# A change to a kernel

A Trainium2 kernel in raw Bass. Each change is traced through the code before it is run; then its result is given, and at the end why.

## The inputs

From the reference program:

~~~python
D_MODEL = 1024
BATCH = 1
SEQ = 512
DEPTH = 2
N_MIXERS = 2
RMS_EPS = 1e-6
NEG_INF = -1e30
A_HEADS = 16
A_KV_HEADS = 4
A_HEAD_DIM = D_MODEL // A_HEADS
A_WINDOW = 128
A_BLOCK = 128
A_IN = (A_HEADS + 2 * A_KV_HEADS) * A_HEAD_DIM
B_HEADS = 8
B_HEAD_DIM = D_MODEL // B_HEADS
B_CONV = 4
B_CHUNK = 64
B_IN = 4 * D_MODEL + 4 * B_HEADS
N_GROUPS = 4
EXPERTS_PER_GROUP = 8
N_EXPERTS = N_GROUPS * EXPERTS_PER_GROUP
TOP_K = 2
D_EXPERT = D_MODEL // 4
kernel_name = "hybrid_swa_gdn_hmoe_encoder"
_drawn_inputs = setup_inputs
def setup_inputs(seed: int = 0) -> dict:
    key = jax.random.key(seed)
    ks = jax.random.split(key, 24)
    n_a = (DEPTH + 1) // 2
    n_b = DEPTH // 2
    f32 = jnp.float32
    def nrm(k, shape, fan_in):
        return jax.random.normal(k, shape, f32) * fan_in ** -0.5
    def gain(k, shape):
        return 1.0 + 0.02 * jax.random.normal(k, shape, f32)
    dt = jnp.exp(jax.random.uniform(ks[12], (n_b, 2, B_HEADS), f32, math.log(1e-3), math.log(1e-1)))
    return {
        "x": jax.random.normal(ks[0], (BATCH, SEQ, D_MODEL), f32),
        "norm_mix": gain(ks[1], (DEPTH, D_MODEL)),
        "norm_ffn": gain(ks[2], (DEPTH, D_MODEL)),
        "attn_w_in": nrm(ks[3], (n_a, D_MODEL, A_IN), D_MODEL),
        "attn_q_gain": gain(ks[4], (n_a, A_HEAD_DIM)),
        "attn_k_gain": gain(ks[5], (n_a, A_HEAD_DIM)),
        "attn_sink": 0.5 * jax.random.normal(ks[6], (n_a, A_HEADS), f32),
        "attn_w_out": nrm(ks[7], (n_a, A_HEADS * A_HEAD_DIM, D_MODEL), A_HEADS * A_HEAD_DIM),
        "gdn_w_in": nrm(ks[8], (n_b, D_MODEL, B_IN), D_MODEL),
        "gdn_conv": nrm(ks[9], (n_b, B_CONV, 3 * D_MODEL), B_CONV),
        "gdn_a_log": jnp.log(jax.random.uniform(ks[10], (n_b, 2, B_HEADS), f32, 1.0, 16.0)),
        "gdn_dt_bias": dt + jnp.log(-jnp.expm1(-dt)),
        "gdn_o_gain": gain(ks[11], (n_b, B_HEAD_DIM)),
        "gdn_w_out": nrm(ks[13], (n_b, D_MODEL, D_MODEL), D_MODEL),
        "moe_w_group": nrm(ks[14], (DEPTH, D_MODEL, N_GROUPS), D_MODEL),
        "moe_b_group": 0.01 * jax.random.normal(ks[15], (DEPTH, N_GROUPS), f32),
        "moe_w_expert": nrm(ks[16], (DEPTH, D_MODEL, N_EXPERTS), D_MODEL),
        "moe_b_expert": 0.01 * jax.random.normal(ks[17], (DEPTH, N_EXPERTS), f32),
        "moe_w_gate": nrm(ks[18], (DEPTH, N_EXPERTS, D_MODEL, D_EXPERT), D_MODEL),
        "moe_w_up": nrm(ks[19], (DEPTH, N_EXPERTS, D_MODEL, D_EXPERT), D_MODEL),
        "moe_w_down": nrm(ks[20], (DEPTH, N_EXPERTS, D_EXPERT, D_MODEL), D_EXPERT),
    }
def setup_inputs(seed=0):
    import zlib
    import numpy as np
    out = dict(_drawn_inputs(seed))
    spreads = {}
    factors = {'attn_k_gain': 2.669, 'gdn_o_gain': 2.962, 'moe_b_group': 2.872, 'attn_sink': 3.303}
    for name, (base, spread) in spreads.items():
        noise = np.random.default_rng([zlib.crc32(name.encode()), seed]).standard_normal(out[name].shape)
        drawn = base * np.exp(spread * noise) if base else spread * noise
        out[name] = __import__('jax').numpy.asarray(drawn.astype(out[name].dtype))
    for name, factor in factors.items():
        out[name] = (out[name] * factor).astype(out[name].dtype)
    return out
~~~

## The kernel

This version passes the check below. Parts that the changes do not touch are left out, as marked.

~~~python
import numpy as np
import concourse.bass as bass
from concourse import mybir
from concourse.alu_op_type import AluOpType as ALU
from contextlib import ExitStack
F32 = mybir.dt.float32
F32R = mybir.dt.float32r
I32 = mybir.dt.int32
ACT = mybir.ActivationFunctionType
AX = mybir.AxisListType.X
P = 128
D = 1024
SEQ = 512
TT = SEQ // P
KC = D // P
EPS = 1e-6
PANEL = 512
A_HEADS, A_KV, A_DH = 16, 4, 64
# ... lines 19 to 22 left out
B_HEADS, B_DK = 8, 128
B_IN = 4 * D + 4 * B_HEADS
GROUPS, PER_GROUP = 4, 8
EXPERTS = GROUPS * PER_GROUP
F = D // 4
FC = F // P
SLOTS = 64
HALF = D // 2
PASSES = -(-SEQ // SLOTS)
ROWS = PASSES * SLOTS
# ... lines 33 to 38 stand in the diff
    ctx = ExitStack()
    with ctx:
        def sb(name, shape, dt=F32):
            return ctx.enter_context(nc.sbuf_tensor(name, shape, dt))
        def sem(name):
            return ctx.enter_context(nc.semaphore(name))
        def dram(name, shape):
            return nc.dram_tensor(name, shape, F32, kind="Internal").ap()
# ... lines 47 to 52 stand in the diff
        ht_r, gain_r, ring_r, arena_r = [sb(n + "_r", shape, F32R) for n, shape in SHARED]
        x = sb("x", [P, TT, D])
        hn = sb("hn", [P, TT, D])
# ... lines 56 to 62 left out
        bank = [ctx.enter_context(nc.psum_tensor(f"bank{i}", [P, PANEL], F32)) for i in range(8)]
        def cut(at, *shape):
            size = int(np.prod(shape))
            view = arena[:, at:at + size]
            if len(shape) == 2:
                view = view.rearrange("p (a b) -> p a b", a=shape[0])
            if len(shape) == 3:
                view = view.rearrange("p (a b c) -> p a b c", a=shape[0], b=shape[1])
            return view
        def flat_view(v):
            return v.rearrange("p a b -> p (a b)")
        class Layout:
            def __init__(self):
                self.at = 0
            def take(self, *shape):
                view = cut(self.at, *shape)
# ... lines 79 to 87 stand in the diff
        PAIR = 2 * KC * PANEL
        flat_ring = [v[:, :, :].rearrange("p r n -> p (r n)") for v in (ring, ring_r)]
        Q_AT = 17408 - 4096
        gain2 = arena[:, 17408:18432]
        SPLIT = (0, 1, 3, 4)
        def panel(n, high=False, rounded=False):
            at = n % 2 * PAIR + (KC * PANEL if high else 0)
            return flat_ring[rounded][:, at:at + KC * PANEL].rearrange("p (c n) -> p c n", c=KC)
# ... lines 96 to 112 left out
        panel_high, panel_low = sem("panel_high"), {"dve": sem("panel_low_dve"), "pool": sem("panel_low_pool")}
# ... lines 114 to 151 left out
        GU = 2 * KC * F
        ARENA_SLOT = 8960
# ... lines 154 to 167 stand in the diff
            return dn_home[slot].rearrange("p (m n) -> p m n", m=FC)
        def nth_use(of, l, e):
            return l * of.count(of[e]) + of[:e].count(of[e]) + 1
        def user_before(of, e):
            return max((k for k in range(e) if of[k] == of[e]), default=None)
        const_in = sem("const_in")
        CONSTS_IN, GDN_CONSTS_IN = 16 * 13, 16 * 25
        x_in = [sem(f"rows_in{t}") for t in range(TT)]
        gain_in = [sem("gain_mix_in"), sem("gain_ffn_in")]
        consts = sem("consts")
        ln = {n: sem(f"norm_{n}") for n in ("squared", "mean", "root", "rows")}
        tp = {n: sem(f"turn_{n}") for n in ("turned", "act", "dve")}
        TPN = [0, 2, 3, 5]
        chain = {e: sem(f"{e}_chain") for e in ("dve", "act", "pool")}
        table_in = [sem(f"table_in{l}") for l in range(2)]
# ... lines 183 to 191 left out
            def step(self, ins):
                self.wait(self.mark(ins))
        def square_rows(act, t):
            act.activation(hn[:, t, :], x[:, t, :], ACT.Square,
                           accum_out=norm_s[:, 0, t:t + 1]).then_inc(ln["squared"], 1)
        def norm_root(pool, k, t):
            pool.wait_ge(ln["mean"], TT * k + t + 1)
            pool.tensor_tensor(norm_s[:, 2, t:t + 1], norm_s[:, 1, t:t + 1], mhalf[:, 0:1],
                               ALU.pow).then_inc(ln["root"], 1)
        gains = [gain[:, 0, :], gain[:, 1, :], gain2, gain[:, 0, :]]
        def norm_dve(dve, k, t):
            if t == 0:
                dve.wait_ge(gain_in[k % 2], 16 * (1 + k // 2))
            dve.wait_ge(ln["squared"], TT * k + t + 1)
            dve.tensor_scalar(norm_s[:, 1, t:t + 1], norm_s[:, 0, t:t + 1], 1.0 / D, EPS,
                              ALU.mult, ALU.add).then_inc(ln["mean"], 1)
            dve.wait_ge(ln["root"], TT * k + t + 1)
            dve.scalar_tensor_tensor(out=hn[:, t, :], in0=x[:, t, :], scalar=norm_s[:, 2, t:t + 1],
                                     in1=gains[k], op0=ALU.mult, op1=ALU.mult
                                     ).then_inc(ln["rows"], 1)
        def turn_pe(pe, k, t):
            for half in range(2):
                if t >= 2:
                    pe.wait_ge(tp["dve" if half or k in SPLIT else "act"], TT * k + t - 1)
# ... lines 216 to 218 left out
                last.then_inc(tp["turned"], 1)
        def turn_act(act, k, t):
            if k in SPLIT:
                for half in range(2):
                    act.wait_ge(tp["turned"], 2 * TT * k + 2 * t + 1 + half)
                    last = act.copy(ht_high(k, half)[:, :, t * P:(t + 1) * P],
                                    bank[4 + (2 * t + half) % 4][:, :].rearrange("p (c n) -> p c n", c=4))
                last.then_inc(tp["act"], 1)
                return
            act.wait_ge(tp["turned"], 2 * TT * k + 2 * t + 1)
            act.copy(ht[:, 0:4, t * P:(t + 1) * P],
                     bank[4 + (2 * t) % 4][:, :].rearrange("p (c n) -> p c n", c=4)
                     ).then_inc(tp["act"], 1)
        def turn_dve(dve, k, t):
            if k in SPLIT:
                dve.wait_ge(tp["act"], TT * k + t + 1)
# ... lines 235 to 238 left out
                last.then_inc(tp["dve"], 1)
                return
            dve.wait_ge(tp["turned"], 2 * TT * k + 2 * t + 2)
            dve.tensor_copy(ht[:, 4:8, t * P:(t + 1) * P],
                            bank[4 + (2 * t + 1) % 4][:, :].rearrange("p (c n) -> p c n", c=4)
                            ).then_inc(tp["dve"], 1)
        def turned(eng, k, t):
# ... lines 246 to 251 stand in the diff
                    u = TT * half + t
                    if not half:
                        turned(pe, tpk, t)
                    else:
                        pe.wait_ge(x_half, 2 * TT * k + u - 3)
                    for c in range(KC):
# ... lines 258 to 262 left out
                    if k and u == 0:
                        pe.wait_ge(g["ready"], TT)
                        turn_pe(pe, 4, TT - 1)
                    if half and t:
                        pe.wait_ge(ln["rows"], TT * (2 * k + 1) + t)
# ... lines 268 to 271 left out
            pe.wait_ge(ln["rows"], TT * (2 * k + 1) + TT)
            turn_routed(pe, k, tpk + 1, TT - 1)
            route_pe(pe, k, tpk + 1, TT - 1)
        def turn_routed(pe, l, k, t):
            if t >= 2:
                pe.wait_ge(s["logits"], TT * l + t - 1)
# ... lines 278 to 280 left out
        def route_pe(pe, l, k, t):
# ... lines 282 to 287 left out
            last.then_inc(s["routed"], 1)
        def route_dve(dve, l, t):
            dve.wait_ge(s["routed"], TT * l + t + 1)
            dve.tensor_tensor(logits[:, t, :], route_bank(t)[:, 0:GROUPS + EXPERTS], router_b[:, l, :], ALU.add
                              ).then_inc(s["logits"], 1)
        x_half = sem("x_half")
        def project_back_dve(dve, k, tpk):
            for half in range(2):
                for t in range(TT):
# ... lines 297 to 299 left out
                    dve.tensor_tensor(dst, dst, bank[u % 4][:, :], ALU.add).then_inc(x_half, 1)
# ... lines 301 to 309 left out
        def project_back_act(act, k, tpk):
            for t in range(TT):
                act.wait_ge(x_half, 2 * TT * k + TT + t + 1)
# ... lines 313 to 322 left out
        al.at = at_raw
# ... lines 324 to 337 left out
        a = {n: sem("a_" + n) for n in (
# ... lines 339 to 342 left out
        UNITS_A, PAIRS_A = TT * A_HEADS, A_HEADS // 2
# ... lines 344 to 357 left out
        def attention_pe(pe):
# ... lines 359 to 372 left out
            for i in range(2):
                for t in range(TT):
                    project(i, t)
                    if i == 0 and t < 2:
                        pe.wait_ge(ln["rows"], t + 3)
# ... lines 378 to 423 left out
        def turn_qk(pe, m):
# ... lines 425 to 429 left out
            for t in range(TT):
                src = k_two[:, t, m, :] if m < 4 else hn[:, t, (m - 4) * P:(m - 3) * P]
# ... lines 432 to 481 left out
        def attention_dve(dve, o):
            o.step(dve.scalar_tensor_tensor(out=dist, in0=dist, scalar=-1.0, in1=dist, op0=ALU.mult, op1=ALU.max))
            unit = 0
            def finish(hp):
# ... lines 486 to 491 left out
                dve.tensor_tensor(hn[:, :, hp * P:(hp + 1) * P].rearrange("p n (e d) -> p n e d", e=2),
                                  bank[5 + hp % 2][:, :].rearrange("p (n e d) -> p n e d", n=TT, e=2),
                                  by_block(row_sum[:, 2, g]).unsqueeze(3).to_broadcast([P, TT, 2, A_DH]),
                                  ALU.mult).then_inc(a["heads"], 1)
            def squares(i, t):
                    j, u = IN_ORDER[i], 4 * i + t
                    heads = 4 if j == 2 else 8
                    dve.wait_ge(a["squares"], u + 1)
                    o.wait(o.mark(dve.tensor_reduce(head_ss[:, u, 0, 0:heads],
                                      square[:, u % 2, 0:heads * A_DH].rearrange("p (h d) -> p h d", d=A_DH),
                                      AX, ALU.add)))
                    dve.tensor_scalar(head_ss[:, u, 1, 0:heads], head_ss[:, u, 0, 0:heads], 1.0 / A_DH, EPS,
                                      ALU.mult, ALU.add).then_inc(a["sums"], 1)
# ... lines 505 to 584 left out
        def attention_pool(pool):
            def root(u):
                heads = 4 if u < 4 else 8
                pool.wait_ge(a["sums"], u + 1)
# ... lines 589 to 598 left out
                    root(6 + h)
        DIRS, LEVELS = 2, 7
# ... lines 601 to 607 stand in the diff
        incl = cut(MASKS_AT + 4 * P, DIRS, P)
        below = cut(MASKS_AT + 6 * P, P)
        differ = cut(0, P)
        differ_s = cut(P, HB)
        incl_s = cut(2 * P, DIRS, HB)
        at_least = cut(D, TOP + 1, HB)
        bits = cut(2 * D, 2 * P).bitcast(I32).rearrange("p (w n) -> p w n", w=2)
        odd = cut(2 * D + 2 * P, LEVELS)
# ... lines 616 to 662 left out
        ml.at = 4 * D
# ... lines 664 to 669 left out
        at_y = ml.at
        y_out = ml.take(RING, HALF)
        y_in = [cut(2 * D * t, 2, D) for t in range(TT)]
        ml.at = 2 * D * TT
        logits = ml.take(TT, GROUPS + EXPERTS)
        oh_g = ml.take(TT, GROUPS)
        oh = ml.take(2, TT, EXPERTS)
# ... lines 677 to 686 left out
        most_f = ml.take(1)
        late_f = ml.take(2)
# ... lines 689 to 694 stand in the diff
        nobody = sb("nobody", [P, EXPERTS * ROWS * 2 // P])
        pos_i = sb("pos_i", [P, 2, TT], I32)
        idx_i = sb("idx_i", [P, 2, EXPERTS], I32)
        idx_st = sb("idx_st", [P, 1, 2], I32)
        most_i = sb("most_i", [P, 1], I32)
# ... lines 700 to 706 stand in the diff
        s = {n: sem("moe_" + n) for n in PER}
# ... lines 708 to 720 stand in the diff
            pool.iota(base, [[ROWS, EXPERTS]], base=0, channel_multiplier=0,
                      allow_small_or_imprecise_dtypes=True)
            for k in range(2):
                pool.iota(payload[:, :, 2 * k], [[P, TT]], base=0, channel_multiplier=1,
                          allow_small_or_imprecise_dtypes=True)
                pool.iota(payload[:, :, 2 * k + 1], [[2 * P, TT]], base=2 * k * SEQ, channel_multiplier=2,
# ... lines 727 to 737 left out
            if l == 0:
                pool.wait_ge(masks_made, PAIRS_A + 1)
            else:
                pool.wait_ge(g["ready"], TT)
            for i in range(AHEAD // 2):
                last = pool.memset(xg[:, i, :], 0.0)
            last.then_inc(s["pool_c"], 1)
        def rows_of(e):
            at = SLOTS * (e % 2)
            return xg[at:at + SLOTS, e % AHEAD // 2, :]
        def moe_pool(pool, l, o):
            for t in range(TT):
                norm_root(pool, 2 * l + 1, t)
                pool.wait_ge(ln["rows"], TT * (2 * l + 1) + t + 1)
                pool.dma_start(h_rows[l][t * P:(t + 1) * P, :], hn[:, t, :]).then_inc(s["stored"], 16)
            pool.wait_ge(s["pool_c"], 1 + l * PER["pool_c"])
# ... lines 754 to 760 stand in the diff
                    in_offset=bass.IndirectOffsetOnAxis(ap=idx_i[0:SLOTS, 0, e:e + 1], axis=0),
                    bounds_check=SEQ - 1, oob_is_err=False).then_inc(xg_full[e % AHEAD], 16)
            def scatter(e):
                pool.wait_ge(s["y_copied"], e + 1 + l * PER["y_copied"])
                pool.indirect_dma_start(
# ... lines 766 to 776 stand in the diff
                               ).then_inc(table_in[l], 16)
                pool.wait_ge(s["pos"], 1 + l * PER["pos"])
# ... lines 779 to 787 left out
            def late(e, j, after):
# ... lines 789 to 795 left out
                pool.indirect_dma_start(
                    out=xg[0:SLOTS, 0, :], out_offset=None, in_=h_rows[l],
                    in_offset=bass.IndirectOffsetOnAxis(ap=idx_st[0:SLOTS, 0, 0:1], axis=0),
                    bounds_check=SEQ - 1, oob_is_err=False).then_inc(late_dma[l], 16)
                after("y_copied")
                pool.indirect_dma_start(
                    out=y_rows[l], out_offset=bass.IndirectOffsetOnAxis(ap=idx_st[:, 0, 1:2], axis=0),
                    in_=y_out[:, 0, :], in_offset=None,
                    bounds_check=4 * SEQ - 1, oob_is_err=False).then_inc(late_dma[l], 16)
# ... lines 805 to 809 left out
        def late_passes(eng, l, ready, one_pass):
            eng.wait_ge(s["most"], 1 + l)
            most = eng.value_load(most_i[0:1, 0:1], min_val=0, max_val=SEQ)
            with eng.If(most > SLOTS):
# ... lines 814 to 818 left out
                with eng.Fori(0, EXPERTS) as e:
                    with eng.Fori(1, PASSES) as j:
                        k = e * (PASSES - 1) + j - 1
                        def after(step=None, dma=None, weights=False):
# ... lines 823 to 829 left out
                            eng.wait_ge(s["most"], 1 + l)
# ... lines 831 to 835 left out
        def moe_pe(pe, l):
            pe.wait_ge(s["onehots"], 1 + l * PER["onehots"])
# ... lines 838 to 847 left out
            for n in range(2 * TT):
                pe.wait_ge(s["placed"], n + 1 + l * PER["placed"])
# ... lines 850 to 852 left out
            def turn_rows(e):
                at = slice(SLOTS * (e % 2), SLOTS * (e % 2 + 1))
                for c in range(KC):
                    last = pe.transpose(bank[0][:, c * SLOTS:(c + 1) * SLOTS],
                                        rows_of(e)[:, c::KC], ident[at, at])
                return last
            def gate_and_up(i, slot):
                w = gate_up(slot)
                for c in range(KC):
                    for m in range(FC):
                        last = pe.matmul(bank[1][m * SLOTS:(m + 1) * SLOTS, 0:2 * P].rearrange("p (w n) -> p w n", w=2),
                                         xgt[:, i, c * SLOTS:(c + 1) * SLOTS], w[:, :, c, m::FC],
                                         start=c == 0, stop=c == KC - 1)
                return last
            def down_rows(i, slot):
                d = down(slot)
                for m in range(FC):
                    for half in range(2):
                        last = pe.matmul(bank[3][half * SLOTS:(half + 1) * SLOTS, :],
                                         hidden_t[:, i, m * SLOTS:(m + 1) * SLOTS],
# ... lines 873 to 883 stand in the diff
                pe.wait_ge(s["hid_t"], e + 1 + l * PER["hid_t"])
                if e:
                    pe.wait_ge(s["y_copied"], e + l * PER["y_copied"])
# ... lines 887 to 894 stand in the diff
                    turn(e + 1)
                if e:
                    project_down(e - 1)
                pe.wait_ge(s["hidden"], e + 1 + l * PER["hidden"])
                if e:
                    pe.wait_ge(s["hid_t"], e + l * PER["hid_t"])
                pe.transpose(bank[2][:, 0:P], hidden[:, e % RING, :], ident[:, :]).then_inc(s["hid_turned"], 1)
            def late(e, j, after):
                after(dma=3)
                turn_rows(0).then_inc(late_step[l], 1)
                after("copied")
                after(weights=True)
                gate_and_up(0, GU_LATE).then_inc(late_step[l], 1)
# ... lines 908 to 916 left out
        def moe_act(act, l):
            act.wait_ge(s["dve"], 1 + l * PER["dve"])
            act.activation(g_exp, g_exp, ACT.Exp).then_inc(s["exp_g"], 1)
            act.wait_ge(s["dve"], 2 + l * PER["dve"])
            act.activation(stat[:, 6, :], stat[:, 5, :], ACT.Exp).then_inc(s["exp_e"], 1)
            act.wait_ge(s["idx"], 1 + l * PER["idx"])
            def take(e):
                act.wait_ge(s["turned"], e + 1 + l * PER["turned"])
                act.copy(xgt[:, e % RING, :], bank[0][:, :]).then_inc(s["xgt"], 1)
            take(0)
            for e in range(EXPERTS):
                act.wait_ge(s["up"], e + 1 + l * PER["up"])
                if e or l:
                    act.wait_ge(s["hidden"], e + l * PER["hidden"])
# ... lines 931 to 939 left out
        def moe_dve(dve, l, o):
# ... lines 941 to 950 left out
            dve.wait_ge(s["pool_c"], 1 + l * PER["pool_c"])
            dve.wait_ge(s["logits"], TT * (l + 1))
# ... lines 953 to 963 left out
            dve.tensor_tensor(oh_sum, oh[:, 0], oh[:, 1], ALU.add).then_inc(s["onehots"], 1)
# ... lines 965 to 970 left out
            dve.wait_ge(s["ranks"], 1 + l * PER["ranks"])
            found = bank[1][:, 0:TT * EXPERTS].rearrange("p (t n) -> p t n", t=TT)
            for k in range(2):
                last = dve.tensor_tensor(masked[:, k], found, oh[:, k], ALU.mult)
            o.step(last)
            o.step(dve.tensor_reduce(rank_f.rearrange("p k t -> p (k t)"), masked.rearrange("p k t e -> p (k t) e"),
                                     AX, ALU.add))
            for k in range(2):
# ... lines 979 to 984 stand in the diff
            for w in range(2):
                last = dve.tensor_scalar(idx_i[:, w, :], bank[2][:, w * EXPERTS:(w + 1) * EXPERTS],
                                         first_of[:, w:w + 1], None, ALU.add)
            last.then_inc(s["idx"], 1)
            for k in range(2):
                last = dve.tensor_tensor(masked[:, k], oh[:, k], base.unsqueeze(1).to_broadcast([P, TT, EXPERTS]),
# ... lines 991 to 996 left out
            dve.wait_ge(s["exp_g"], 1 + l * PER["exp_g"])
            dve.wait_ge(s["exp_e"], 1 + l * PER["exp_e"])
# ... lines 999 to 1003 left out
            def take_y(e):
                dve.wait_ge(s["y_sum"], e + 1 + l * PER["y_sum"])
# ... lines 1006 to 1008 left out
            for e in range(EXPERTS):
                dve.wait_ge(s["silu"], e + 1 + l * PER["silu"])
# ... lines 1011 to 1014 left out
                dve.wait_ge(s["hid_turned"], e + 1 + l * PER["hid_turned"])
                dve.tensor_copy(hidden_t[:, e % RING, :], bank[2][:, 0:P]).then_inc(s["hid_t"], 1)
            take_y(EXPERTS - 1)
            def late(e, j, after):
                after(dma=2)
                dve.tensor_copy(idx_st[0:SLOTS, 0, :], late_f[0:SLOTS, :]).then_inc(late_step[l], 1)
                dve.tensor_scalar(idx_st[SLOTS:P, 0, :], late_f[SLOTS:P, :], 1.0, None, ALU.add
# ... lines 1022 to 1024 left out
                after("hid_turned")
                dve.tensor_copy(hidden_t[:, 0, :], bank[2][:, 0:P]).then_inc(late_step[l], 1)
                after("y")
# ... lines 1028 to 1033 stand in the diff
                                            op0=ALU.mult, op1=ALU.add))
        def combine_second(dve, t):
            dve.scalar_tensor_tensor(out=x[:, t, :], in0=y_in[t][:, 1, :],
# ... lines 1037 to 1042 stand in the diff
                    for c in (slice(0, D),) if (k, t) != (1, TT - 1) else (slice(0, HALF), slice(HALF, D)):
                        last = dve.scalar_tensor_tensor(out=x[:, t, c], in0=y_in[t][:, k, c],
                                                        scalar=stat[:, 10 + k, t:t + 1], in1=x[:, t, c],
# ... lines 1046 to 1050 left out
        def send_out(sp):
            for i in range(RING):
                sp.wait_ge(y_stored[i], 16 * slot_uses(2, i))
            for k in range(2):
                for t in range(TT):
                    r0 = k * SEQ + t * P
                    sp.dma_start(y_in[t][:, k, :], y_rows[1].rearrange("(r h) n -> r (h n)", h=2)[r0:r0 + P, :]
                                 ).then_inc(y_sent[TT * k + t], 16)
# ... lines 1059 to 1072 left out
        def rows(w):
            return w.rearrange("(p c) n -> p c n", c=KC)
        HH, HALVES = 4, B_HEADS // 4
        CONV = 4
        CHANNELS = 3 * D // P
        gl = Layout()
        q_tr = gl.take(HH, SEQ)
        k_tr = gl.take(HH, SEQ)
        k_tok = gl.take(HH, TT, P)
        v_tok2 = gl.take(HH, TT, P)
        z_gate = cut(0, TT, D)
        ab_parts = arena_r[:, 12800:12800 + 2 * KC * 4 * B_HEADS].rearrange("p (w c n) -> p w c n", w=2, c=KC)
        state = gl.take(DIRS, HH * P)
        at0 = gl.at
        lm, lt_side = [[gl.take(HH, HB) for _ in range(2)] for _ in range(2)]
# ... lines 1088 to 1094 stand in the diff
        st_of = [[sides_of(v, part) for v in st_buf] for part in range(2)]
        r_one = [r_odd, [sides_of(v, 1) for v in r_even]]
        def r_of(p, l):
# ... lines 1098 to 1112 left out
        conv_l.at = at0
        conv_acc = conv_l.take(2, SEQ)
        silu_out = conv_l.take(2, SEQ)
        sq = conv_l.take(SEQ)
        q_tok = conv_l.take(2, TT, P)
        assert conv_l.at <= gl.at
# ... lines 1119 to 1124 stand in the diff
        o_ss = gl.take(3, TT, B_HEADS)
        conv_w = gl.take(CONV * CHANNELS)
        g_rows = sb("g_rows", [P, 2 * DIRS * B_HEADS])
        o_gain = sb("o_gain", [P, KC])
        conv_rows = sb("conv_rows", [CONV * CHANNELS, P])
        ab_w = sb("ab_w", [P, KC, 4 * B_HEADS])
        NB = DIRS * B_HEADS
        g = {n: sem("gdn_" + n) for n in (
# ... lines 1133 to 1138 left out
        g.update(taps=a["qk_copied"], osq=a["squares"], oss=a["unit"], ors=a["roots"])
# ... lines 1140 to 1169 left out
        def loads_gdn(sp):
            sp.dma_start(ab_w[:, :, :], rows(ap["gdn_w_in"][0])[:, :, 4 * D:]).then_inc(const_in, 16)
# ... lines 1172 to 1175 left out
            for h in range(B_HEADS):
                sp.dma_start(o_gain[h * P // B_HEADS:(h + 1) * P // B_HEADS, :],
                          ap["gdn_o_gain"].rearrange("a (q c) -> (a q) c", c=KC)).then_inc(const_in, 16)
# ... lines 1179 to 1197 left out
        def gdn_pe(pe):
# ... lines 1199 to 1203 left out
            for hf in range(HALVES):
                for U, _, w, h, V in UNITS[12 * hf:12 * hf + 12]:
# ... lines 1206 to 1211 left out
                    unit_sum(pe, U, slice(0 if U >= 4 else SEQ // 2, SEQ)).then_inc(g["proj"], 1)
# ... lines 1213 to 1240 left out
            for half in range(2):
                for t in range(TT):
# ... lines 1243 to 1251 left out
                    if half and t:
                        pe.wait_ge(g["ready"], t)
# ... lines 1254 to 1286 left out
        def to_channels_pe(pe, unit):
# ... lines 1288 to 1295 left out
            src = k_tok[:, h] if w else q_tok[:, U % 2]
# ... lines 1297 to 1690 left out
        def gdn_dve(dve, o):
# ... lines 1692 to 1736 left out
            for t in range(TT):
                dve.wait_ge(g["zs"], TT + t + 1)
                dve.tensor_tensor(hn[:, t, :], hn[:, t, :], z_gate[:, t, :], ALU.mult).then_inc(g["ready"], 1)
# ... lines 1740 to 1749 left out
        def tokens_dve(dve, o, unit):
            U, hf, w, h, V = unit
            src = bank[4 + U % 2][:, :].rearrange("p (t n) -> p t n", t=TT)
            if V is None:
                dve.wait_ge(g["ta"], U + 1)
                dve.tensor_copy(v_tok2[:, h], src).then_inc(g["tok"], 1)
# ... lines 1756 to 1880 left out
        def load_panel(sp, n, src, freed=None):
            if freed:
                sp.wait_ge(*freed)
            sp.dma_start(panel(n), src).then_inc(panel_full[n % 2], 16)
        def load_gate_up(sp, l, e, freed):
            slot, before = GU_OF[e], user_before(GU_OF, e)
# ... lines 1887 to 1895 stand in the diff
                sp.wait_ge(*f)
            sp.dma_start(down(slot), ap["moe_w_down"][l].rearrange("e (p c) n -> e p c n", c=FC)[e]
                         ).then_inc(dn_full[slot], 16)
        def moe_first(sp, l):
            freed = [[(a["heads"], PAIRS_A)], [(g["o2"], 16)]][l]
            load_gate_up(sp, l, 0, freed)
# ... lines 1902 to 1919 stand in the diff
                for at, name in ((0, "moe_w_gate"), (KC * F, "moe_w_up")):
                    src = ap[name][l].rearrange(part, c=KC)[bass.ds(e, 1)].squeeze(0)
                    sp.dma_start(gu_home[GU_LATE][:, at:at + KC * F], src).then_inc(late_weights[l], 16)
                src = ap["moe_w_down"][l].rearrange("e (p c) n -> e p c n", c=FC)[bass.ds(e, 1)].squeeze(0)
                sp.dma_start(down(DN_LATE), src).then_inc(late_weights[l], 16)
            late_passes(sp, l, None, late)
        def load_constants(sp):
            sp.dma_start(gain[:, 1, :], ap["norm_ffn"][0:1, :].to_broadcast([P, D])).then_inc(gain_in[1], 16)
            sp.dma_start(sink, ap["attn_sink"].to_broadcast([P, A_HEADS])).then_inc(const_in, 16)
# ... lines 1929 to 1932 left out
            for l in range(2):
                sp.dma_start(router[:, l, :, 0:GROUPS], rows(ap["moe_w_group"][l])).then_inc(const_in, 16)
                sp.dma_start(router[:, l, :, GROUPS:], rows(ap["moe_w_expert"][l])).then_inc(const_in, 16)
# ... lines 1936 to 1940 left out
        def _(sp):
            for t in range(TT):
                sp.dma_start(x[:, t, :], ap["x"][0, t * P:(t + 1) * P, :]).then_inc(x_in[t], 16)
            for i, j in enumerate(IN_ORDER):
                load_panel(sp, i, rows(ap["attn_w_in"][0])[:, :, j * PANEL:(j + 1) * PANEL],
# ... lines 1946 to 1948 left out
            for j in range(2):
                load_panel(sp, 3 + j, rows(ap["attn_w_out"][0])[:, :, j * PANEL:(j + 1) * PANEL],
                           (a["proj"], 4 * j + 8))
# ... lines 1952 to 1959 stand in the diff
            used = [(s["up"], 27), (s["y_sum"], 32)] + [(g["proj"], 4), (g["proj"], 8), (g["av"], 8), (g["proj"], 16)]
            for i in range(6):
                at = (i % 3) * D + (i // 3) * PANEL
# ... lines 1963 to 1972 left out
            sp.dma_start(gain[:, 0, :], ap["norm_ffn"][1:2, :].to_broadcast([P, D])).then_inc(gain_in[1], 16)
# ... lines 1974 to 1976 left out
        def _(pool):
# ... lines 1978 to 1997 left out
            pool.wait_ge(a["heads"], PAIRS_A)
# ... lines 1999 to 2007 left out
        def _(act):
            act.dma_start(gain[:, 0, :], ap["norm_mix"][0:1, :].to_broadcast([P, D])).then_inc(gain_in[0], 16)
            for t in range(TT):
                act.wait_ge(x_in[t], 16)
# ... lines 2012 to 2020 left out
            act.wait_ge(a["heads"], PAIRS_A)
# ... lines 2022 to 2025 left out
            act.wait_ge(s["y_sum"], EXPERTS)
# ... lines 2027 to 2039 left out
        def _(pe):
            pe.wait_ge(consts, 2)
            for t in range(2):
                pe.wait_ge(ln["rows"], t + 1)
                turn_pe(pe, 0, t)
            attention_pe(pe)
            pe.wait_ge(a["heads"], PAIRS_A)
# ... lines 2047 to 2050 left out
            for t in range(2):
                pe.wait_ge(ln["rows"], 2 * TT + t + 1)
# ... lines 2053 to 2057 left out
            pe.wait_ge(ln["rows"], 2 * TT + 3)
            turn_pe(pe, 3, 2)
            first_unit_half(pe, 2)
            pe.wait_ge(ln["rows"], 2 * TT + 4)
# ... lines 2062 to 2067 left out
        def _(dve):
# ... lines 2069 to 2112 left out
def kernel(**inputs):
# ... lines 2114 to 2124 left out
    done = run_bass_kernel_spmd(nc, [arrays], core_ids=[0])
    return done.results[0]["out_0"]
~~~

## The check

Each version is built for the chip and then run in the instruction-level simulator with its race detector on. The run must end, and the outputs must be finite and agree with the reference within bounds. A version can fail by a data race, a semaphore race, a deadlock, NaN or inf, wrong values, a read of memory that it has not written, or a refusal by the build. The simulator fills memory that was never written with NaN and refuses most reads of bytes that still belong to an earlier tile. The race detector takes semaphore waits and drains, with what follows from them, as order. Queue order serves between TensorE's matmuls and transposes, except in the row-tile case below; on another engine it does not order a compute instruction's write after an earlier compute instruction's read, whatever the distance. It also counts as data races, when nothing orders them, two engines on one PSUM bank and 32-partition quadrant, reads included; two matmuls from different row tiles of one tiling mode into one bank and quadrant; and two Pool instructions in which different Q7 cores both read or both write the same 16 partitions, the cores being counted from each operand's start partition. A wait on an engine's compute instruction covers its earlier compute instructions. Most reads of SBUF or PSUM bytes last written under another tensor's name are refused, padding included.

## Change 1, to the kernel above

~~~diff
--- before.py
+++ after.py
@@ -33,6 +33,7 @@
 NOBODY = 60000
 RING = 3
 AHEAD = 4
+EARLY = 2
 SLOT = (2 * KC * F) + FC * D
 REPEL = -1e30
 def build(nc, ap, out):
@@ -47,6 +48,7 @@
         h_rows = [dram(f"h_rows{l}", [SEQ, D]) for l in range(2)]
         tables = [dram(f"slot_table{l}", [EXPERTS * ROWS, 2]) for l in range(2)]
         y_rows = [dram(f"y_rows{l}", [4 * SEQ, HALF]) for l in range(2)]
+        x_rows = [dram(f"x_rows{l}", [SEQ, D]) for l in range(2)]
         SHARED = (("ht", [P, KC, SEQ]), ("gain", [P, 2, D]), ("ring", [P, RING, SLOT]), ("arena", [P, 18432]))
         with ExitStack() as scope:
             ht, gain, ring, arena = [scope.enter_context(nc.sbuf_tensor(n, shape, F32)) for n, shape in SHARED]
@@ -79,9 +81,8 @@
                 self.at += int(np.prod(shape))
                 assert self.at <= 18432, self.at
                 return view
-        GU_SLOTS, DN_SLOTS = 6, 7
-        gate_full = [sem(f"gate_full{i}") for i in range(GU_SLOTS)]
-        up_full = [sem(f"up_full{i}") for i in range(GU_SLOTS)]
+        GU_SLOTS, DN_SLOTS = 7, 8
+        gu_full = [sem(f"gu_full{i}") for i in range(GU_SLOTS)]
         dn_full = [sem(f"dn_full{i}") for i in range(DN_SLOTS)]
         panel_full = [sem(f"panel_full{i}") for i in range(2)]
         PANELS_A = 5
@@ -154,14 +155,16 @@
         DN = FC * D
         in_ring = lambda at, size: flat_ring[False][:, at:at + size]
         gu_home = [arena[:, ARENA_SLOT:ARENA_SLOT + GU], in_ring(PAIR, GU), in_ring(PAIR + GU, GU), in_ring(0, GU),
-                   ht[:, :, :].rearrange("p c n -> p (c n)"), hn[:, :, :].rearrange("p t n -> p (t n)")]
+                   ht[:, :, :].rearrange("p c n -> p (c n)"), hn[:, :, :].rearrange("p t n -> p (t n)"),
+                   x[:, :, :].rearrange("p t n -> p (t n)")]
+        X_HOME, GAIN2_HOME = 6, 7
         spare = sb("spare", [P, DN])
         dn_home = [arena[:, ARENA_SLOT + GU:ARENA_SLOT + SLOT], in_ring(2 * PAIR, DN), spare[:, :],
                    arena[:, 2 * D:2 * D + DN], in_ring(GU, DN), in_ring(GU + DN, DN),
-                   gain[:, :, :].rearrange("p w n -> p (w n)")]
+                   gain[:, :, :].rearrange("p w n -> p (w n)"), arena[:, 18432 - DN:18432]]
         GU_LATE, DN_LATE = 3, 2
-        GU_OF = [e % GU_SLOTS for e in range(EXPERTS - 1)] + [GU_LATE]
-        DN_OF = [e % DN_SLOTS for e in range(EXPERTS)]
+        GU_OF = [e % GU_SLOTS for e in range(EXPERTS - 4)] + [0, 3, 4, 5]
+        DN_OF = [e % DN_SLOTS for e in range(EXPERTS - 1)] + [0]
         def gate_up(slot):
             return gu_home[slot].rearrange("p (w c m) -> p w c m", w=2, c=KC)
         def down(slot):
@@ -246,6 +249,7 @@
             eng.wait_ge(tp["act"], TT * k + t + 1)
             eng.wait_ge(tp["dve"], TT * k + t + 1)
         back = sem("back_sum")
+        x_kept, x_again = sem("x_kept"), sem("x_again")
         def project_back_pe(pe, k, n, tpk):
             for half in range(2):
                 for t in range(TT):
@@ -601,7 +605,7 @@
         TOP, HB = LEVELS - 1, P // 2
         SIDES = (slice(0, HB), slice(HB, P))
         MASKS = 7
-        MASKS_AT = 17408 - MASKS * P
+        MASKS_AT = 15360
         side_masks = cut(MASKS_AT, TOP + 2, HB)
         level = [None] + [side_masks[:, l - 1, :] for l in range(1, TOP)]
         seed, unit = side_masks[:, TOP - 1, :], side_masks[:, TOP, :]
@@ -689,6 +693,7 @@
         assert ml.at <= ARENA_SLOT and ARENA_SLOT + SLOT <= MASKS_AT
         at_slot = cut(at_xgt, 2, TT, P)
         entries = cut(at_y, 2, TT, 2 * EXPERTS)
+        picked = cut(at_y + HALF, EARLY, TT * SLOTS)
         key = cut(at_hidden, TT, EXPERTS)
         oh_sum = cut(at_hidden + TT * EXPERTS, TT, EXPERTS)
         masked = cut(at_hidden + 2 * TT * EXPERTS, 2, TT, EXPERTS)
@@ -700,7 +705,7 @@
         late_dma = [sem(f"late_dma{l}") for l in range(2)]
         late_weights = [sem(f"late_weights{l}") for l in range(2)]
         late_step = [sem(f"late_step{l}") for l in range(2)]
-        PER = dict(most=1, stored=16 * TT, routed=TT, logits=TT, pool_c=1, dve=2, exp_g=1, exp_e=1, onehots=1,
+        PER = dict(picked=EARLY, most=1, stored=16 * TT, routed=TT, logits=TT, pool_c=1, dve=2, exp_g=1, exp_e=1, onehots=1,
                    ranks=1, pos=1, placed=2 * TT, lists=1, idx=1, combined=TT)
         PER.update({n: EXPERTS for n in ("st", "turned", "xgt", "up", "silu", "hidden", "hid_turned", "hid_t",
                                          "y_sum", "y_copied")})
@@ -708,13 +713,14 @@
         xg_full = [sem(f"xg_full{i}") for i in range(AHEAD)]
         y_stored = [sem(f"y_stored{i}") for i in range(RING)]
         y_back = x_in
-        y_sent = x_in + gate_full[0:TT]
-        Y_SENT = [16 + 32] * TT + [32 * GU_OF.count(i) for i in range(TT)]
+        y_sent = x_in + gu_full[0:TT]
+        Y_SENT = [16 + 32] * TT + [2 * 32 * GU_OF.count(i) for i in range(TT)]
         XG0 = [0, 11]
         def slot_uses(l, s):
             return sum(1 for e in range(EXPERTS) if e % RING == s) * l
         def rows_in(l, e):
-            return 16 * (EXPERTS // AHEAD * l + e // AHEAD + 1)
+            made = e % AHEAD < EARLY
+            return 16 * ((EXPERTS // AHEAD - made) * l + e // AHEAD + 1 - made)
         def moe_constants(pool, l, o):
             pool.iota(revs, [[-1, EXPERTS]], base=64, channel_multiplier=0,
                       allow_small_or_imprecise_dtypes=True)
@@ -754,7 +760,7 @@
             pool.wait_ge(s["idx"], 1 + l * PER["idx"])
             pool.wait_ge(s["stored"], 16 * TT * (l + 1))
             def gather(e):
-                if e >= AHEAD:
+                if e >= EARLY + AHEAD:
                     pool.wait_ge(s["turned"], e - AHEAD + 1 + l * PER["turned"])
                 pool.indirect_dma_start(
                     out=rows_of(e), out_offset=None, in_=h_rows[l],
@@ -766,11 +772,11 @@
                     out=y_rows[l], out_offset=bass.IndirectOffsetOnAxis(ap=idx_i[:, 1, e:e + 1], axis=0),
                     in_=y_out[:, e % RING, :], in_offset=None,
                     bounds_check=4 * SEQ - 1, oob_is_err=False).then_inc(y_stored[e % RING], 16)
-            for e in range(AHEAD):
+            for e in range(EARLY, EARLY + AHEAD):
                 gather(e)
             for e in range(EXPERTS):
-                if e + AHEAD < EXPERTS:
-                    gather(e + AHEAD)
+                if e + EARLY + AHEAD < EXPERTS:
+                    gather(e + EARLY + AHEAD)
                 scatter(e)
             def ready():
                 pool.dma_start(tables[l].rearrange("(p r) w -> p (r w)", p=P), nobody[:, :]
@@ -873,11 +879,20 @@
                                          d[:, m, half * HALF:(half + 1) * HALF],
                                          start=m == 0, stop=m == FC - 1)
                 return last
+            def pick_rows(e):
+                for c in range(KC):
+                    for t in range(TT):
+                        last = pe.matmul(bank[0][:, c * SLOTS:(c + 1) * SLOTS], hn[:, t, c::KC],
+                                         picked[:, e, t * SLOTS:(t + 1) * SLOTS], start=t == 0, stop=t == TT - 1)
+                return last
             def turn(e):
-                pe.wait_ge(xg_full[e % AHEAD], rows_in(l, e))
+                if e < EARLY:
+                    pe.wait_ge(s["picked"], e + 1 + l * PER["picked"])
+                else:
+                    pe.wait_ge(xg_full[e % AHEAD], rows_in(l, e))
                 if e:
                     pe.wait_ge(s["xgt"], e + l * PER["xgt"])
-                turn_rows(e).then_inc(s["turned"], 1)
+                (pick_rows if e < EARLY else turn_rows)(e).then_inc(s["turned"], 1)
             def project_down(e):
                 slot = DN_OF[e]
                 pe.wait_ge(dn_full[slot], 16 * nth_use(DN_OF, l, e))
@@ -887,8 +902,7 @@
                 down_rows(e % RING, slot).then_inc(s["y_sum"], 1)
             def body(e):
                 slot = GU_OF[e]
-                pe.wait_ge(gate_full[slot], 16 * nth_use(GU_OF, l, e))
-                pe.wait_ge(up_full[slot], 16 * nth_use(GU_OF, l, e))
+                pe.wait_ge(gu_full[slot], 32 * nth_use(GU_OF, l, e))
                 pe.wait_ge(s["xgt"], e + 1 + l * PER["xgt"])
                 gate_and_up(e % RING, slot).then_inc(s["up"], 1)
                 if e < EXPERTS - 1:
@@ -979,6 +993,17 @@
                 for t in range(TT):
                     dve.tensor_scalar(at_slot[:, k, t, :], slot_no, rank_f[:, k, t:t + 1], None, ALU.is_equal
                                       ).then_inc(s["placed"], 1)
+            for e in range(EARLY):
+                for t in range(TT):
+                    last = dve.tensor_scalar(picked[:, e, t * SLOTS:(t + 1) * SLOTS], at_slot[:, 0, t, 0:SLOTS],
+                                             oh[:, 0, t, e:e + 1], None, ALU.mult)
+                o.step(last)
+                for t in range(TT):
+                    mine = picked[:, e, t * SLOTS:(t + 1) * SLOTS]
+                    last = dve.scalar_tensor_tensor(out=mine, in0=at_slot[:, 1, t, 0:SLOTS],
+                                                    scalar=oh[:, 1, t, e:e + 1], in1=mine,
+                                                    op0=ALU.mult, op1=ALU.add)
+                last.then_inc(s["picked"], 1)
             o.step(dve.tensor_reduce(most_f, bank[1][:, TT * EXPERTS:(TT + 1) * EXPERTS], AX, ALU.max))
             dve.tensor_copy(most_i[:, :], most_f).then_inc(s["most"], 1)
             dve.wait_ge(s["lists"], 1 + l * PER["lists"])
@@ -1028,6 +1053,8 @@
                 dve.tensor_copy(y_out[:, 0, :], bank[3][:, :]).then_inc(late_step[l], 1)
             late_passes(dve, l, None, late)
         def combine_best(dve, t, o):
+            if t == 0:
+                dve.wait_ge(x_again, 16 * TT)
             dve.wait_ge(y_back[t], 16 + 32)
             o.step(dve.scalar_tensor_tensor(out=x[:, t, :], in0=y_in[t][:, 0, :],
                                             scalar=stat[:, 10, t:t + 1], in1=x[:, t, :],
@@ -1037,6 +1064,7 @@
                                      scalar=stat[:, 11, t:t + 1], in1=x[:, t, :],
                                      op0=ALU.mult, op1=ALU.add).then_inc(s["combined"], 1)
         def finish_dve(dve, o):
+            dve.wait_ge(x_again, 16 * TT * 2)
             for k in range(2):
                 for t in range(TT):
                     dve.wait_ge(y_sent[TT * k + t], Y_SENT[TT * k + t] + 16)
@@ -1088,7 +1116,6 @@
         w_buf, r_even = [[gl.take(HH, P) for _ in range(2)] for _ in range(2)]
         r_odd, s_low = [[gl.take(HH, HB) for _ in range(2)] for _ in range(2)]
         s_buf, st_buf = [[gl.take(HH, P) for _ in range(2)] for _ in range(2)]
-        lt_late = [gl.take(HH, HB) for _ in range(2)]
         def sides_of(v, part=0):
             return flat_view(v)[:, part * HH * HB:(part + 1) * HH * HB].rearrange("p (h n) -> p h n", h=HH)
         w_low, top_sum = [[sides_of(v, part) for v in w_buf] for part in range(2)]
@@ -1119,6 +1146,8 @@
         o_square = cut(4 * D, 2, D)
         assert gl.at <= MASKS_AT
         gl.at = MASKS_AT + MASKS * P
+        lt_late = [gl.take(HH, HB) for _ in range(2)]
+        gl.at = 17408
         small = {n: gl.take(TT, DIRS * B_HEADS) for n in
                  ("a", "e", "bias", "g", "gc", "tot", "eg", "lb", "dl", "kd")}
         qk_ss = gl.take(2, HALVES * 2 * HH, TT)
@@ -1887,9 +1916,9 @@
             for f in (freed if before is None else [(s["up"], before + 1 + l * PER["up"])]):
                 sp.wait_ge(*f)
             part = "e (p c) f -> e p (c f)"
-            for at, full, name in ((0, gate_full, "moe_w_gate"), (KC * F, up_full, "moe_w_up")):
+            for at, name in ((0, "moe_w_gate"), (KC * F, "moe_w_up")):
                 src = ap[name][l].rearrange(part, c=KC)[e]
-                sp.dma_start(gu_home[slot][:, at:at + KC * F], src).then_inc(full[slot], 16)
+                sp.dma_start(gu_home[slot][:, at:at + KC * F], src).then_inc(gu_full[slot], 16)
         def load_down(sp, l, e, freed):
             slot, before = DN_OF[e], user_before(DN_OF, e)
             for f in (freed if before is None else [(s["y_sum"], before + 1 + l * PER["y_sum"])]):
@@ -1902,18 +1931,36 @@
             load_down(sp, l, 0, freed)
         def moe_sync(sp, l):
             b = 2 * TT * l
-            kept_rows = [(s["stored"], 16 * TT * (l + 1)), (tp["turned"], 2 * TT * (TPN[2 * l + 1] + 1))]
+            kept_rows = [(s["stored"], 16 * TT * (l + 1)), (s["turned"], EXPERTS * l + EARLY)]
             half_way, done = [(back, b + TT)], [(back, b + 2 * TT)]
-            gu_freed = [None, half_way, half_way, done, [(s["routed"], TT * (l + 1))], kept_rows]
+            x_spilled = [(x_kept, 16 * TT * (l + 1)), (ln["rows"], TT * (2 * l + 2))]
+            gu_freed = [None, half_way, half_way, done, [(s["routed"], TT * (l + 1))], kept_rows, x_spilled]
             ring_end = [[(a["heads"], PAIRS_A)], [(g["zp"], 8)]][l]
             dn_freed = [None, ring_end, [(const_in, CONSTS_IN)], [(s["pool_c"], l + 1)], done, done,
-                        [(ln["rows"], TT * (2 * l + 2))]]
-            load_down(sp, l, 1, dn_freed[1])
-            load_down(sp, l, 2, dn_freed[2])
-            for e in range(1, EXPERTS):
-                load_gate_up(sp, l, e, gu_freed[GU_OF[e]])
-                for k in {1: (), 2: (3,), 3: (4,), 4: (5,), 5: (6,), 6: ()}.get(e, (e,)):
-                    load_down(sp, l, k, dn_freed[DN_OF[k]])
+                        [(ln["rows"], TT * (2 * l + 2))], [[(a["heads"], PAIRS_A)], [(g["ready"], TT)]][l]]
+            for k in (1, 2, GAIN2_HOME):
+                load_down(sp, l, k, dn_freed[k])
+            for e in (1, 2):
+                load_gate_up(sp, l, e, gu_freed[e])
+            load_down(sp, l, 3, dn_freed[3])
+            for t in range(TT):
+                sp.wait_ge(x_half, 2 * TT * l + TT + t + 1)
+                sp.dma_start(x_rows[l][t * P:(t + 1) * P, :], x[:, t, :]).then_inc(x_kept, 16)
+            load_gate_up(sp, l, 3, gu_freed[3])
+            for k in (4, 5, 6):
+                load_down(sp, l, k, dn_freed[k])
+            for e in (4, X_HOME, 5):
+                load_gate_up(sp, l, e, gu_freed[e])
+            for e in range(GU_SLOTS, EXPERTS):
+                load_gate_up(sp, l, e, None)
+                if e >= DN_SLOTS:
+                    load_down(sp, l, e, None)
+            if l == 0:
+                sp.wait_ge(s["y_sum"], max(e for e in range(EXPERTS) if DN_OF[e] == GAIN2_HOME) + 1)
+                sp.dma_start(gain2, ap["norm_mix"][1:2, :].to_broadcast([P, D])).then_inc(gain_in[0], 16)
+            sp.wait_ge(s["up"], EXPERTS * l + max(e for e in range(EXPERTS) if GU_OF[e] == X_HOME) + 1)
+            for t in range(TT):
+                sp.dma_start(x[:, t, :], x_rows[l][t * P:(t + 1) * P, :]).then_inc(x_again, 16)
             def late(e, j, after):
                 after()
                 part = "e (p c) f -> e p (c f)"
@@ -1952,8 +1999,6 @@
                 if j == 0:
                     sp.wait_ge(const_in, CONSTS_IN)
                     loads_gdn(sp)
-            sp.wait_ge(a["sums"], 12)
-            sp.dma_start(gain2, ap["norm_mix"][1:2, :].to_broadcast([P, D])).then_inc(gain_in[0], 16)
             moe_first(sp, 0)
             moe_sync(sp, 0)
             w_in, w_out = rows(ap["gdn_w_in"][0]), rows(ap["gdn_w_out"][0])
~~~

### Trace

1. Diff inventory.
- `EARLY = 2`, and DRAM `x_rows`.
- `gate_full`/`up_full` merge into `gu_full`; gate/up slots go 6 to 7 (new home: `x`) and down slots 7 to 8 (new home: arena 16384:18432). `GU_OF` and `DN_OF` change.
- Semaphores `x_kept`, `x_again`, `picked`.
- `MASKS_AT` moves 16512 to 15360; `lt_late` moves behind the masks.
- `picked` is cut at `at_y + HALF`. `Y_SENT`, `rows_in` and the gather distance change.
- `pick_rows` on PE into `bank[0]`; DVE builds `picked`.
- `x_again` waits in combine and finish. SP's load order is rewritten, `x` is spilled and restored, and the `gain2` load moves.

2. Slot tables. `GU_OF` is e % 7 for e = 0..27, then 28→0, 29→3, 30→4, 31→5. Uses: slots 0, 3, 4, 5 five each; 1, 2, 6 four each. `DN_OF` is e % 8 up to 30, then 31→0, so slot 7 serves 7, 15, 23. `load_gate_up` issues two DMAs of +16; PE waits `32 * nth_use`, the full sum. Could a later load fill an earlier wait? Within a layer, a reload waits `s["up"]` of the previous user, which follows PE's wait on that slot. Closed.

3. `Y_SENT` for `gu_full[0]` is 2·32·5 = 320, which is ten uses of 32; slot 1 gives 256. `send_out` adds 16 after its `y_stored` waits, long after PE's last weight wait. The counts agree.

4. Arena sums. `gl`: 8192 + state 1024 = 9216; `lm, lt_side` 1024 → 10240; `w_buf, r_even` 2048 → 12288; `r_odd, s_low` 1024 → 13312; `s_buf, st_buf` 2048 → 15360. The printed takes meet `gl.at <= MASKS_AT` exactly. Masks end at 16256 and `lt_late` at 16768, below 17408. `ARENA_SLOT + SLOT` = 15104 ≤ 15360. No refusal here.

5. Does down home 7 (16384:18432) hit live bytes? Masks stop at 16256, and arena down slot 0 stops at 15104. In layer 0 the load waits `a["heads"]`, the last of the attention that owned `Q_AT`..17408. `gain2` is loaded after `y_sum` ≥ 24, past expert 23, and norm 2 waits `gain_in[0]` ≥ 32. In layer 1 the load waits `g["ready"]` ≥ 4, the end of GDN's output, so `lt_late` and `small` are done with. Lines placing the split halves of `ht` are left out.

6. The `x` spill. SP waits `x_half` ≥ 8l + 4 + t + 1, the second half of row block t, then stores `x[:, t, :]`. Slot 6's first load waits `x_kept` ≥ 64(l+1) and `ln["rows"]` ≥ 4(2l+2): spill landed, norm finished reading x. Restore waits `s["up"]` ≥ 32l + 28, past expert 27, the last user. `combine_best` waits `x_again` 64 and `finish_dve` 128. The DRAM read follows the `x_kept` wait on the same SP program. Closed.

7. Slot 5 is `hn`. `pick_rows` reads `hn[:, t, c::KC]` for experts 0 and 1. The load waits `stored` and `turned` ≥ 32l + 2, which covers the picks and PE's earlier turns. That needs only weight slot 0 for `body(0)`, so SP's order 4, 6, 5 makes no cycle.

8. `pick_rows` shapes. Stationary [128,128], moving [128,64], output `bank[0][:, c*64:(c+1)*64]`, the layout `turn_rows` gives. Groups run one after another, so a `start` clearing the bank's bits harms no open group, by the Trainium skill's PSUM page.

9. Does skipping the gather remove a guard? Before, `turn(0)` waited for `idx` through Pool. Now `bank[0]` may be written as soon as `picked` arrives. DVE still reads `bank[1]` for `most_f` and `bank[2]` for `idx_i`. Gate/up writes `bank[1]` only after `xgt`, and ACT waits `s["idx"]` before its first copy. That same wait protects `at_slot`, which lies under `xgt`. DVE's older `bank[0]` reads precede `picked`. Closed by `act.wait_ge(s["idx"], ...)`.

10. `picked` takes at_y+512..1024, which is `y_out` slot 1; `entries` takes 2·4·64 = 512 before it. `take_y(1)` overwrites after `y_sum` 2, behind both picks. In layer 1, expert 31's scatter from slot 1 (31 % 3) finished before the combine.

11. Gathers. `rows_in`: expert 4 in layer 0 gives 16·(0+1+1−1) = 16, the first use; in layer 1, 16·8, after seven. Expert 2 gives 16, then 16·9. `gather(6)` waits `turned` 3, whose reader used the same rows (expert 2). Pool issues `gather(e+6)` before `scatter(e)`: it needs `turned` e+3, made in `body(e+1)`, which needs `y_copied` only up to e−1 or so; those need scatters three older. No cycle. The last gather is 31 at e = 25.

12. DVE's pick. The first four `tensor_scalar`s read `at_slot[:, 0, t]`, written on DVE with only `.then_inc(s["placed"], 1)`; no DVE wait lies between. Each read trails its write by eight instructions (write 0, read 8). The Trainium skill's Vector page reports stale reads between consecutive DVE operations, and that one intervening operation removes them. The check's stated any-distance rule concerns a write after a read, not this. The second loop, on `at_slot[:, 1]` and `mine`, follows `o.step(last)`. So this read remains the uncertain point without being a shown fault.

13. Values. `picked` is the slot one-hot times the expert one-hot summed over both choices; the product picks `hn` rows, the rows stored in `h_rows`. Empty slots give zeros. Slots 0:64 match `idx_i[0:SLOTS]`.

14. Panels after layer 0: `(s["up"], 27)` now exceeds the last ring users of slots 1 and 2 (24), and `y_sum` 32 covers slot 3 and its neighbours.

15. Forecast. Slot counts, spill order and bank guards hold. The riskiest new access is DVE's unfenced read of `at_slot[:, 0]`, a possible data race; its distance of eight instructions makes it likely to be accepted. `x` as a weight slot is closed by `x_kept`, `s["up"]` and `x_again`. A pass is the likelier outcome.

Verdict before the run: it passes the check (chance of passing: 66 in 100).

### Result

The version failed with a data race.

~~~text
RaceCondition: Single-core race (core 0)
READ(arena) without proper synchronization with prior op WRITE(arena) which is DVE instruction #399, but this READ is only synchronized with DVE instructions through #398.
Prior Instruction I-11885 : DVE TensorScalarPtr wait:S[dve_chain]>=58 out=[dt.float32@arena_set+4096:[[18432, 128], [1, 128]]] in=[dt.float32@arena_set+8784:[[18432, 128], [1, 128]], dt.float32@arena_set+8914:[[18432, 128], [1, 1]]] op0=AluOpType.is_equal reverse0=False op1=AluOpType.bypass reverse1=False apply_transpose=False is_tensor_scalar_addr=False is_scalar_tensor_tensor=False is_tensor_tensor_scan=False negate_second_output=False  update:S[moe_placed]++1
Current Instruction I-11893 : DVE TensorScalarPtr out=[dt.float32@arena_set+7040:[[18432, 128], [1, 64]]] in=[dt.float32@arena_set+4096:[[18432, 128], [1, 64]], dt.float32@arena_set+8352:[[18432, 128], [1, 1]]] op0=AluOpType.mult reverse0=False op1=AluOpType.bypass reverse1=False apply_transpose=False is_tensor_scalar_addr=False is_scalar_tensor_tensor=False is_tensor_tensor_scan=False negate_second_output=False 
~~~

## Trying a fix

Step 12 already found this fault. I-11885, DVE #399, writes `at_slot[:, 0, 0]` at arena 4096 and I-11893 reads it for `picked` at 7040, with DVE synchronized only through #398. A DVE wait on all `placed` increments must stand before the first pick.

~~~diff
--- before.py
+++ after.py
@@ -994,4 +994,5 @@
                     dve.tensor_scalar(at_slot[:, k, t, :], slot_no, rank_f[:, k, t:t + 1], None, ALU.is_equal
                                       ).then_inc(s["placed"], 1)
+            dve.wait_ge(s["placed"], 2 * TT + l * PER["placed"])
             for e in range(EARLY):
                 for t in range(TT):
~~~

The wait counts eight `placed` increments a layer, all from DVE instructions issued just before it, so it orders both halves of `at_slot` before every pick and cannot deadlock. The in-place second loop already follows `o.step(last)`. The remaining risk is a fault that the first one hid: the moved masks and `lt_late`, the weight slot in `x`, or a reader on a left-out line of the arena's new down slot. The printed counts agree, so a pass is likelier. Chance of passing: 72 in 100.

The patched version passed the check.

The run confirms the cure: the patched version passed, though it was not run on a chip. `dve.wait_ge` on `placed` gives up only the start of the first pick before all eight `at_slot` writes are done. A threshold four lower would cover the `at_slot[:, 0]` writes that the first loop reads, and `o.step(last)` already orders the rest. The early picks and the `x` weight slot stay whole.

## Why change 1 failed

The check's rule decides: semaphore waits and drains, with what follows from them, are order, and between compute instructions queue order serves only TensorE's matmuls and transposes, except in the row-tile case. An increment orders nothing until someone waits on it. Before the change the readers of `at_slot` were on PE, as far as the printed `pe.wait_ge(s["placed"], ...)` shows (the lines that read are left out), so DVE needed no wait of its own for them.

On a chip, likely only the checker objects: the Trainium skill's Vector page measured stale same-engine reads between consecutive operations and says one intervening DVE operation removes them. Seven intervene here. Page and message differ on that; the page reports measurements, not a guarantee for this pair, and the chip was not run.

The trace in hindsight. Step 12 found the very pair, counted the distance of eight correctly, and then let it go. It noted that the check's "whatever the distance" clause is about a write after a read, and left a read after a write open when operations intervene. The check admits waits and drains as order, with queue order granted only to TensorE, so DVE distance earns nothing. The step also answered a checker question with the Vector page's chip measurement.

The printed code showed the gap: the first pick loop reads `at_slot[:, 0, t, 0:SLOTS]` with no DVE wait before it, while the second loop sits behind `o.step(last)`.

Step 15 repeated the error by ranking this as likely accepted. The recounted numbers elsewhere hold: five and four slot uses, 320 and 256 for `Y_SENT`, 15360 and 16768 in the arena, `turned` e+3 for `gather(e + 6)`. Step 12's place is the only one that the patched version touches.

To carry over. When a change makes an engine other than TensorE read what that same engine wrote, look for a wait or a drain that orders the write first: a wait on the write, on a later compute instruction of that engine, or on something that itself follows such a wait. An increment that nobody waits on and intervening instructions do not count as order for this check.
